# A change to a kernel

A Trainium2 kernel in Tile. Each change is traced through the code before it is run; then its result is given, and at the end why.

## The inputs

From the reference program:

~~~python
D_MODEL = 1024
BATCH = 1
SEQ = 1024
DEPTH = 1
N_MIXERS = 2
D_FF = 4 * D_MODEL
EPS = 1e-6
GLA_HEADS = 4
GLA_DK = D_MODEL // 2
GLA_DV = D_MODEL
GLA_HEAD_K = GLA_DK // GLA_HEADS
GLA_HEAD_V = GLA_DV // GLA_HEADS
GLA_GATE_RANK = 16
GLA_GATE_NORM = 16.0
GLA_CHUNK = 64
GLA_IN = 2 * GLA_DK + 2 * GLA_DV + GLA_GATE_RANK
FOX_HEADS = 16
FOX_HEAD_DIM = D_MODEL // FOX_HEADS
FOX_BLOCK = 128
FOX_IN = 3 * D_MODEL + FOX_HEADS + D_MODEL
kernel_name = "gla_fox_interleaved_hybrid"
_drawn_inputs = setup_inputs
def setup_inputs(seed: int = 0) -> dict:
    key = jax.random.key(seed)
    ks = jax.random.split(key, 24)
    f32 = jnp.float32
    nrm = lambda k, shape, fan_in: jax.random.normal(k, shape, f32) * (fan_in ** -0.5)
    gain = lambda k, n: 1.0 + 0.05 * jax.random.normal(k, (n,), f32)
    return {
        "x": jax.random.normal(ks[0], (BATCH, SEQ, D_MODEL), f32),
        "l0_norm_mix": gain(ks[1], D_MODEL),
        "l0_w_in": nrm(ks[2], (D_MODEL, GLA_IN), D_MODEL),
        "l0_w_gk_up": nrm(ks[3], (GLA_GATE_RANK, GLA_DK), GLA_GATE_RANK),
        "l0_b_gk": 0.1 * jax.random.normal(ks[4], (GLA_DK,), f32),
        "l0_g_onorm": gain(ks[5], GLA_HEAD_V),
        "l0_w_out": nrm(ks[6], (GLA_DV, D_MODEL), GLA_DV),
        "l0_norm_ffn": gain(ks[7], D_MODEL),
        "l0_w_ff1": nrm(ks[8], (D_MODEL, D_FF), D_MODEL),
        "l0_w_ff2": nrm(ks[9], (D_FF, D_MODEL), D_FF),
        "l1_norm_mix": gain(ks[10], D_MODEL),
        "l1_w_in": nrm(ks[11], (D_MODEL, FOX_IN), D_MODEL),
        "l1_b_f": jax.random.uniform(ks[12], (FOX_HEADS,), f32, 1.0, 5.0),
        "l1_g_q": gain(ks[13], FOX_HEAD_DIM),
        "l1_g_k": gain(ks[14], FOX_HEAD_DIM),
        "l1_w_out": nrm(ks[15], (D_MODEL, D_MODEL), D_MODEL),
        "l1_norm_ffn": gain(ks[16], D_MODEL),
        "l1_w_ff1": nrm(ks[17], (D_MODEL, D_FF), D_MODEL),
        "l1_w_ff2": nrm(ks[18], (D_FF, D_MODEL), D_FF),
        "final_norm": gain(ks[19], D_MODEL),
    }
def setup_inputs(seed=0):
    import zlib
    import numpy as np
    out = dict(_drawn_inputs(seed))
    spreads = {}
    factors = {}
    for name, (base, spread) in spreads.items():
        noise = np.random.default_rng([zlib.crc32(name.encode()), seed]).standard_normal(out[name].shape)
        drawn = base * np.exp(spread * noise) if base else spread * noise
        out[name] = __import__('jax').numpy.asarray(drawn.astype(out[name].dtype))
    for name, factor in factors.items():
        out[name] = (out[name] * factor).astype(out[name].dtype)
    return out
~~~

## The kernel

This version passes the check below.

~~~python
from contextlib import ExitStack
import concourse.bass as bass
import concourse.tile as tile
from concourse import mybir
from concourse._compat import with_exitstack
from concourse.masks import make_identity
F32 = mybir.dt.float32
F32R = mybir.dt.float32r
BF16 = mybir.dt.bfloat16
U16 = mybir.dt.uint16
I32 = mybir.dt.int32
AF = mybir.ActivationFunctionType
ALU = mybir.AluOpType
P = 128
T = 1024
D = 1024
KT = D // P
TT = T // P
H = 4
DV = 256
FF = 4096
NF = FF // P
EPS = 1e-6
GN = 1.0 / 16.0
QS = 128.0 ** -0.5
MID = 63
LEVELS = (64, 32, 16, 8, 4, 2, 1)
RANGE = 960.0
def order_after(tc, inst, other):
    tc.add_manual_dep(
        inst.ins, other.ins.name,
        mybir.DependencyInfo(mybir.DependencyClass.Sync, mybir.DependencyReason.DATA),
        reason="memory of the earlier phase",
    )
def pairs(a, b, span=None):
    n, m = span or len(a), len(b)
    i = j = 0
    while i < len(a) or j < m:
        if j * n <= i * m and j < m or i == len(a):
            b[j]()
            j += 1
        else:
            a[i]()
            i += 1
@with_exitstack
def hybrid_trunk(ctx: ExitStack, tc: tile.TileContext, x, xT, w_head, w_r, w_gk, w_up,
                 w_out, w_ff1, w_ff2, vecs, g_fin, out):
    nc = tc.nc
    act, dve, pe, pool = nc.scalar, nc.vector, nc.tensor, nc.gpsimd
    sb = ctx.enter_context(tc.tile_pool(name="sb", bufs=1))
    ps = ctx.enter_context(tc.tile_pool(name="ps", bufs=1, space=bass.MemoryType.PSUM))
    act.preload_act_table_set("natural_log_exp_and_others")
    BUFS = dict(big=4, raw=2, w8=3, v8=2, qk=5, og=8, L=2, t4=3, at=1, t2=2, c4=2,
                S=1, Shl=1, on=2, wup=1, st=8, mm=5, gl=3)
    SHAPE = dict(big=[P, 8, 512], raw=[P, 1024], w8=[P, 2, 1024], v8=[P, 2, 1024], qk=[P, 1024],
                 og=[P, 1024], L=[P, 2, 512], t4=[P, 2, 512], at=[P, 512], t2=[P, 512],
                 c4=[P, 1024], S=[P, DV], Shl=[P, 2, DV], on=[P, DV], wup=[P, 512], st=[P, 8],
                 mm=[P, 512], gl=[P, 512])
    count = [0]
    def new(tag, dtype=F32):
        count[0] += 1
        pool_ = ps if tag in ("mm", "gl") else sb
        return pool_.tile(SHAPE[tag], dtype, tag=tag, bufs=BUFS[tag], name=f"{tag}{count[0]}")
    def f32(ap):
        return ap.bitcast(F32)
    def flat(ap):
        return ap.rearrange("p a b -> p (a b)")
    def mm(o, w, m, start, stop):
        pe.matmul(o, w, m, start=start, stop=stop)
    def mm3(o, whi, wlo, mhi, mlo, start, stop):
        mm(o, whi, mhi, start, False)
        mm(o, whi, mlo, False, False)
        mm(o, wlo, mhi, False, stop)
    def split(hi, lo, src):
        act.activation(hi, src, AF.Copy)
        dve.tensor_tensor(lo, src, f32(hi), op=ALU.subtract)
    vec = sb.tile([P, 30], F32, name="vec")
    nc.scalar.dma_start(vec[:, 0:22], vecs)
    g_mix, b_gk, g_on, g_ffn = vec[:, 0:8], vec[:, 8:12], vec[:, 12:14], vec[:, 14:22]
    one, eps, nb_gk = vec[:, 22:23], vec[:, 23:24], vec[:, 24:28]
    pool.memset(one, 1.0)
    pool.memset(eps, EPS)
    pool.tensor_scalar(nb_gk, b_gk, -1.0, None, op0=ALU.mult)
    ident = sb.tile([P, P], F32, name="ident")
    make_identity(nc, ident)
    ones = sb.tile([P, P], F32, name="ones")
    pool.memset(ones, 1.0)
    cmask = sb.tile([P, 1, P], F32, name="cmask")
    pool.memset(cmask, 1.0)
    pool.affine_select(cmask[:, 0, :], cmask[:, 0, :], [[1, P]], ALU.is_ge, 0.0, base=0, channel_multiplier=-1)
    top = sb.tile([P, 8 * H], F32, name="top")
    def rstd_of(y, ss, n, cnt):
        st = new("st")
        a, t = st[:, 0:n], new("st")[:, 0:n]
        act.activation(y, ss, AF.Ln, scale=1.0 / cnt, bias=eps)
        act.activation(y, y, AF.Exp, scale=-0.5)
        dve.tensor_scalar(a, ss, 1.0 / cnt, EPS, op0=ALU.mult, op1=ALU.add)
        dve.tensor_tensor(t, y, y, op=ALU.mult)
        dve.scalar_tensor_tensor(t, t, -0.5, a, op0=ALU.mult, op1=ALU.mult)
        dve.scalar_tensor_tensor(y, t, 1.5, y, op0=ALU.add, op1=ALU.mult)
    def bc(ap, shape):
        return ap.to_broadcast(shape)
    def unit(src, tag="w8", cuts=1):
        raw = new("raw")
        hl = new(tag, F32R)
        with tc.high_priority():
            n = 1024 // cuts
            for c in range(cuts):
                cs = slice(c * n, (c + 1) * n)
                nc.sync.dma_start(raw[:, cs], src[:, cs])
                split(hl[:, 0, cs], hl[:, 1, cs], raw[:, cs])
        return hl
    def run(general):
        stat = {n: sb.tile([P, w], F32, tag=n, bufs=1, name=f"{n}{int(general)}")
                for n, w in dict(ss1=8, rstd1=8, ss2=8, rstd2=8, ss3=16, rstd3=8).items()}
        ss1, rstd1, ss2, rstd2, ss3, rstd3 = (stat[n] for n in ("ss1", "rstd1", "ss2", "rstd2", "ss3", "rstd3"))
        xs = [[new("big", F32R) for hl in range(2)] for hf in range(2)]
        def X(hf, hl, kt):
            return xs[hf][hl][:, kt, :]
        def xtok(t, hl, kt):
            return xs[t // 4][hl][:, kt, (t % 4) * P:(t % 4) * P + P]
        def load_x(kt):
            raw = new("og")
            g = g_mix[:, kt:kt + 1]
            for hf in range(2):
                r = raw[:, hf * 512:(hf + 1) * 512]
                if kt == 0:
                    nc.scalar.dma_start(r, xT[kt * P:(kt + 1) * P, hf * 512:(hf + 1) * 512])
                elif hf == 0:
                    nc.scalar.dma_start(raw, xT[kt * P:(kt + 1) * P, :])
                dve.tensor_scalar(X(hf, 0, kt), r, g, None, op0=ALU.mult)
                dve.scalar_tensor_tensor(X(hf, 1, kt), r, g, f32(X(hf, 0, kt)), op0=ALU.mult, op1=ALU.subtract)
        pq = [new("mm") for _ in range(2)]
        pk = [new("mm") for _ in range(2)]
        pv = [new("mm")] + [new("gl") for _ in range(3)]
        u = None
        for kt in range(KT):
            if kt % 2 == 0:
                u = unit(w_head[0, kt // 2], cuts=2 if kt == 0 else 1)
            load_x(kt)
            w = [u[:, hl, (kt % 2) * 512:(kt % 2) * 512 + 512] for hl in range(2)]
            st, sp = kt == 0, kt == KT - 1
            for hf in range(2):
                for o, c0 in ((pq, 0), (pk, P)):
                    mm3(o[hf], w[0][:, c0:c0 + P], w[1][:, c0:c0 + P], X(hf, 0, kt), X(hf, 1, kt), st, sp)
                for t in range(4 * hf, 4 * hf + 4):
                    o = pv[t // 2][:, (t % 2) * DV:(t % 2) * DV + DV]
                    mm3(o, xtok(t, 0, kt), xtok(t, 1, kt), w[0][:, 256:512], w[1][:, 256:512],
                        st and t % 2 == 0, sp and t % 2 == 1)
        for t in range(TT):
            xr = new("og")
            nc.sync.dma_start(xr, x[t * P:(t + 1) * P, :])
            act.activation(xr, xr, AF.Square, accum_out=ss1[:, t:t + 1])
        rstd_of(rstd1, ss1, 8, D)
        rbc = new("c4")
        for hf in range(2):
            dg = new("t2")
            pb = new("mm")
            for c in range(4):
                cs = slice(c * P, c * P + P)
                dve.tensor_scalar(dg[:, cs], ident, rstd1[:, hf * 4 + c:hf * 4 + c + 1], None, op0=ALU.mult)
                mm(pb[:, cs], ones, dg[:, cs], True, True)
            act.activation(rbc[:, hf * 512:(hf + 1) * 512], pb, AF.Copy)
        def half(hf):
            return slice(hf * 512, hf * 512 + 512)
        def evac_q(dst, hf, p_, scale):
            if scale is None:
                dve.tensor_tensor(dst[:, half(hf)], p_, rbc[:, half(hf)], op=ALU.mult)
            else:
                dve.scalar_tensor_tensor(dst[:, half(hf)], p_, scale, rbc[:, half(hf)], op0=ALU.mult, op1=ALU.mult)
        def evac_v(v8, t, p_):
            c = t % 4
            dst = [v8[:, hl, c * DV:(c + 1) * DV] for hl in range(2)]
            act.activation(dst[0], p_, AF.Copy, scale=rstd1[:, t:t + 1])
            dve.scalar_tensor_tensor(dst[1], p_, rstd1[:, t:t + 1], f32(dst[0]), op0=ALU.mult, op1=ALU.subtract)
        q, k, A, v, og = {}, {}, {}, {}, {}
        q[0], k[0] = new("qk"), new("qk")
        for hf in range(2):
            evac_q(q[0], hf, pq[hf], QS)
            evac_q(k[0], hf, pk[hf], None)
        for hf in range(2):
            v[0, hf] = new("v8", F32R)
            for t in range(4 * hf, 4 * hf + 4):
                evac_v(v[0, hf], t, pv[t // 2][:, (t % 2) * DV:(t % 2) * DV + DV])
        wgr = new("og")
        nc.sync.dma_start(wgr[:, 0:128], w_gk)
        wgs = new("og", F32R)
        wgr3 = wgr[:, 0:128].rearrange("p (k r) -> p k r", r=16)
        wgs5 = wgs.rearrange("p (k g b r) -> p k g b r", k=8, g=4, b=2)
        for g in range(4):
            split(wgs5[:, :, g, 0, :], wgs5[:, :, g, 1, :], wgr3)
        wur = new("og")
        for g in range(8):
            nc.sync.dma_start(wur[g * 16:(g + 1) * 16, 0:512], w_up)
        wus = new("wup", F32R)
        act.activation(wus, wur[:, 0:512], AF.Copy)
        for r0 in (32, 96):
            rs = slice(r0, r0 + 32)
            dve.tensor_tensor(wus[rs, :], wur[rs, 0:512], f32(wus[rs, :]), op=ALU.subtract)
        gk = new("c4", F32R)
        for hf in range(2):
            pg = new("mm")
            for kt in range(KT):
                for hl in range(2):
                    mm(pg, wgs[:, kt * P:(kt + 1) * P], X(hf, hl, kt), kt == 0 and hl == 0, kt == KT - 1 and hl == 1)
            tg = new("t2")
            dve.tensor_tensor(tg, pg, rbc[:, half(hf)], op=ALU.mult)
            act.activation(gk[:, half(hf)], tg, AF.Copy)
            dve.tensor_tensor(gk[64:128, half(hf)], tg[64:128, :], f32(gk[64:128, half(hf)]), op=ALU.subtract)
        ops = {}
        state = {}
        def gate(h, hf):
            if hf == 0:
                A[h] = new("qk")
            zp = new("gl")
            mm(zp, wus[:, h * P:(h + 1) * P], gk[:, half(hf)], True, True)
            l, r = new("t2"), new("t2")
            act.activation(l, zp, AF.Abs, bias=b_gk[:, h:h + 1])
            act.activation(l, l, AF.Exp, scale=-1.0)
            act.activation(l, l, AF.Ln, bias=one)
            act.activation(r, zp, AF.Relu, scale=-1.0, bias=nb_gk[:, h:h + 1])
            dve.tensor_tensor(r, r, l, op=ALU.add)
            ah = A[h][:, half(hf)]
            for c in range(4):
                cs = slice(c * P, c * P + P)
                dve.tensor_tensor_scan(ah[:, cs], ones, r[:, cs], 0.0, op0=ALU.mult, op1=ALU.add)
        def chunks(ap):
            return ap.rearrange("p (c t) -> p c t", t=P)
        def prep_fast(h, hf):
            a = chunks(A[h][:, half(hf)])
            L = new("L")
            lq, lk = L[:, 0, :], L[:, 1, :]
            dve.tensor_tensor(chunks(lq), a, bc(a[:, :, MID:MID + 1], [P, 4, P]), op=ALU.subtract)
            act.activation(lk, lq, AF.Exp, scale=GN)
            act.activation(lq, lq, AF.Exp, scale=-GN)
            e = state[h, hf] = new("st")
            e3 = e.rearrange("p (b c) -> p b c", b=2)
            act.activation(e3[:, 0, :].unsqueeze(2), a[:, :, MID:MID + 1], AF.Exp, scale=-GN)
            pool.tensor_copy(e3[:, 1, :].unsqueeze(2), chunks(lq)[:, :, P - 1:P])
            pool.tensor_copy(top[:, 8 * h + 4 * hf:8 * h + 4 * hf + 4].unsqueeze(2), a[:, :, P - 1:P])
            dve.tensor_tensor(lq, lq, q[h][:, half(hf)], op=ALU.mult)
            dve.tensor_tensor(lk, lk, k[h][:, half(hf)], op=ALU.mult)
            dp = new("gl")
            for c in range(4):
                cs = slice(c * P, c * P + P)
                mm(dp[:, cs], lk[:, cs], lq[:, cs], True, True)
            at = new("at")
            dve.tensor_tensor(chunks(at), chunks(dp), bc(cmask, [P, 4, P]), op=ALU.mult)
            finish_prep(h, hf, at, lq, lk)
        def finish_prep(h, hf, at, lq, lk):
            ah, qb, kd = (new("t4", F32R) for _ in range(3))
            split(ah[:, 0, :], ah[:, 1, :], at)
            split(qb[:, 0, :], qb[:, 1, :], lq)
            kp = new("gl")
            for c in range(4):
                cs = slice(c * P, c * P + P)
                pe.transpose(kp[:, cs], lk[:, cs], ident)
            split(kd[:, 0, :], kd[:, 1, :], kp)
            ops[h, hf] = ah, qb, kd
        def prep_general(h, hf):
            a = A[h][:, half(hf)]
            qh, kh = q[h][:, half(hf)], k[h][:, half(hf)]
            at = new("at")
            pool.memset(at, 0.0)
            dp = new("gl")
            for c in range(4):
                cs = slice(c * P, c * P + P)
                mm(dp[:, cs], kh[:, cs], qh[:, cs], True, True)
            dve.copy_predicated(chunks(at), bc(ident.bitcast(I32).unsqueeze(1), [P, 4, P]), chunks(dp))
            for s in LEVELS:
                nb = 64 // s
                L = new("L")
                lq, lk = L[:, 0, :], L[:, 1, :]
                a3 = a.rearrange("p (n t) -> p n t", t=2 * s)
                d3 = lq.rearrange("p (n t) -> p n t", t=2 * s)
                q3 = qh.rearrange("p (n t) -> p n t", t=2 * s)
                dve.tensor_tensor(d3, a3, bc(a3[:, :, s - 1:s], [P, 4 * nb, 2 * s]), op=ALU.subtract)
                act.activation(d3[:, :, s:], d3[:, :, s:], AF.Exp, scale=-GN)
                act.activation(d3[:, :, :s], d3[:, :, :s], AF.Exp, scale=GN)
                dve.tensor_tensor(lk, lq, kh, op=ALU.mult)
                dve.tensor_tensor(d3[:, :, s:], d3[:, :, s:], q3[:, :, s:], op=ALU.mult)
                lp = new("gl")
                for c in range(4):
                    mm(lp[:, c * 64:(c + 1) * 64], lk[:, c * P:(c + 1) * P], d3[:, c * nb:(c + 1) * nb, s:], True, True)
                a4 = at.rearrange("p (c n t) -> p c n t", c=4, t=2 * s)[:, :, :, s:]
                m4 = bc(level_mask[s].bitcast(U16).rearrange("p o (n t) -> p o n t", t=s), [P, 4, nb, s])
                dve.copy_predicated(a4, m4, lp[:, 0:256].rearrange("p (c n t) -> p c n t", c=4, t=s))
            L = new("L")
            lq, lk = L[:, 0, :], L[:, 1, :]
            act.activation(lq, a, AF.Exp, scale=-GN)
            e = state[h, hf] = new("st")
            e3 = e.rearrange("p (b c) -> p b c", b=2)
            pool.memset(e3[:, 0, :], 1.0)
            pool.tensor_copy(e3[:, 1, :].unsqueeze(2), chunks(lq)[:, :, P - 1:P])
            dve.tensor_tensor(lq, lq, qh, op=ALU.mult)
            dve.tensor_tensor(chunks(lk), chunks(a), bc(chunks(a)[:, :, P - 1:P], [P, 4, P]), op=ALU.subtract)
            act.activation(lk, lk, AF.Exp, scale=GN)
            dve.tensor_tensor(lk, lk, kh, op=ALU.mult)
            finish_prep(h, hf, at, lq, lk)
        def chunk(h, c):
            hf, cc = c // 4, c % 4
            (ah, qb, kd), v8 = ops[h, hf], v[h, hf]
            ks = slice(cc * P, cc * P + P)
            vs = slice(cc * DV, cc * DV + DV)
            o_, s_ = new("gl"), None
            o = o_[:, 0:DV]
            if c > 0:
                S = state[h, "S"]
                mm3(o, qb[:, 0, ks], qb[:, 1, ks], S[:, 0, :], S[:, 1, :], True, False)
            mm3(o, ah[:, 0, ks], ah[:, 1, ks], v8[:, 0, vs], v8[:, 1, vs], c == 0, True)
            if c < TT - 1:
                s_ = o_[:, DV:2 * DV]
                mm3(s_, kd[:, 0, ks], kd[:, 1, ks], v8[:, 0, vs], v8[:, 1, vs], True, True)
                e = state[h, hf].rearrange("p (b c) -> p b c", b=2)
                if general:
                    g_here, g_next = e[:, 1, cc:cc + 1], None
                else:
                    en = state[h, (c + 1) // 4].rearrange("p (b c) -> p b c", b=2)
                    g_here, g_next = state.get((h, "g")), new("st")[:, 0:1]
                    pool.tensor_tensor(g_next, e[:, 1, cc:cc + 1], en[:, 0, (c + 1) % 4:(c + 1) % 4 + 1], op=ALU.mult)
                    state[h, "g"] = g_next
                if c == 0:
                    state[h, "Z"] = new("S")
                    dve.tensor_copy(state[h, "Z"], s_)
                else:
                    dve.scalar_tensor_tensor(state[h, "Z"], state[h, "Z"], g_here, s_, op0=ALU.mult, op1=ALU.add)
                S = state[h, "S"] = new("Shl", F32R)
                Z = state[h, "Z"]
                if general:
                    split(S[:, 0, :], S[:, 1, :], Z)
                else:
                    act.activation(S[:, 0, :], Z, AF.Copy, scale=g_next)
                    dve.scalar_tensor_tensor(S[:, 1, :], Z, g_next, f32(S[:, 0, :]), op0=ALU.mult, op1=ALU.subtract)
            if c == 0:
                og[2 * h], og[2 * h + 1] = new("og"), new("og")
            ss = new("st")
            on = new("on")
            act.activation(on, o, AF.Square, accum_out=ss[:, 0:1])
            rstd_of(ss[:, 1:2], ss[:, 0:1], 1, DV)
            act.activation(on, o, AF.Copy, scale=ss[:, 1:2])
            tp = new("gl")
            for j in range(2):
                pe.transpose(tp[:, j * P:(j + 1) * P], on[:, j * P:(j + 1) * P], ident)
            for j in range(2):
                act.activation(og[2 * h + j][:, c * P:(c + 1) * P], tp[:, j * P:(j + 1) * P], AF.Copy,
                               scale=g_on[:, j:j + 1])
        prep = prep_general if general else prep_fast
        def gla_steps(h):
            res = [lambda hf=hf: gate(h, hf) for hf in range(2)]
            if not general:
                res += [lambda hf=hf: prep(h, hf) for hf in range(2)]
            for hf in range(2):
                if general:
                    res.append(lambda hf=hf: prep(h, hf))
                res += [lambda c=c: chunk(h, c) for c in range(4 * hf, 4 * hf + 4)]
            return res
        def proj(u, hf):
            p_ = new("mm")
            for kt in range(KT):
                ws = slice(kt * P, (kt + 1) * P)
                mm3(p_, u[:, 0, ws], u[:, 1, ws], X(hf, 0, kt), X(hf, 1, kt), kt == 0, kt == KT - 1)
            return p_
        def q_steps(h):
            box = {}
            def go(which, hf):
                if hf == 0:
                    box["u"] = unit(w_head[h, which])
                    (q, k)[which][h] = new("qk")
                evac_q((q, k)[which][h], hf, proj(box["u"], hf), (QS, None)[which])
            return [lambda w=w, hf=hf: go(w, hf) for w in range(2) for hf in range(2)]
        def v_steps(h):
            box = {}
            def go(t):
                if t == 0:
                    box["u"] = [unit(w_head[h, 2]), unit(w_head[h, 3])]
                if t % 4 == 0:
                    v[h, t // 4] = new("v8", F32R)
                p_ = new("mm")
                for kt in range(KT):
                    u = box["u"][kt // 4]
                    ws = slice((kt % 4) * DV, (kt % 4 + 1) * DV)
                    mm3(p_[:, 0:DV], xtok(t, 0, kt), xtok(t, 1, kt), u[:, 0, ws], u[:, 1, ws], kt == 0, kt == KT - 1)
                evac_v(v[h, t // 4], t, p_[:, 0:DV])
            return [lambda t=t: go(t) for t in range(TT)]
        def r_steps(h):
            box = {}
            def go(j, hf):
                if hf == 0:
                    box[j] = unit(w_r[2 * h + j])
                rr, e = new("t2"), new("t2")
                dve.tensor_tensor(rr, proj(box[j], hf), rbc[:, half(hf)], op=ALU.mult)
                act.activation(e, rr, AF.Exp, scale=-1.0)
                act.activation(e, e, AF.Ln, bias=one)
                act.activation(e, e, AF.Exp, scale=-1.0)
                dve.tensor_tensor(rr, rr, e, op=ALU.mult)
                o = og[2 * h + j][:, half(hf)]
                box["last"] = dve.tensor_tensor(o, o, rr, op=ALU.mult)
                return box["last"]
            return [lambda j=j, hf=hf: go(j, hf) for hf in range(2) for j in range(2)]
        pairs(gla_steps(0), q_steps(1) + v_steps(1))
        pairs(gla_steps(1), q_steps(2) + r_steps(0) + v_steps(2))
        pairs(gla_steps(2), q_steps(3) + r_steps(1) + v_steps(3))
        pairs(gla_steps(3), r_steps(2))
        last = [f() for f in r_steps(3)][1]
        ogs = [[new("big", F32R) for hl in range(2)] for hf in range(2)]
        for hf in range(2):
            for i in range(8):
                split(ogs[hf][0][:, i, :], ogs[hf][1][:, i, :], og[i][:, half(hf)])
        x1 = {}
        wtags = ["w8", "w8", "w8", "v8", "v8"]
        wn = [0]
        def unit2(src):
            wn[0] += 1
            return unit(src, wtags[(wn[0] - 1) % 5])
        def out_proj(hf, dh, units):
            for c in range(4):
                t = hf * 4 + c
                if t not in x1:
                    x1[t] = new("qk") if t < 5 else flat(new("L" if t < 7 else "t4"))
                    order_after(tc, nc.sync.dma_start(x1[t], x[t * P:(t + 1) * P, :]), last)
                p_ = new("mm")
                ks = slice(c * P, c * P + P)
                for kt in range(KT):
                    u = units[kt // 2]
                    ws = slice((kt % 2) * 512, (kt % 2) * 512 + 512)
                    mm3(p_, ogs[hf][0][:, kt, ks], ogs[hf][1][:, kt, ks], u[:, 0, ws], u[:, 1, ws],
                        kt == 0, kt == KT - 1)
                xd = x1[t][:, half(dh)]
                dve.tensor_tensor(xd, p_, xd, op=ALU.add)
        x1t = {}
        def X1(hf, hl, kt):
            if hf == 0:
                return x1t[0, hl, kt // 2][:, half(kt % 2)]
            return x1t[1, hl][:, kt, :]
        def norm2(hf):
            xn = []
            for c in range(4):
                t = hf * 4 + c
                xt = flat(new("t4")) if c < 2 else new("c4")
                act.activation(xt, x1[t], AF.Square, accum_out=ss2[:, t:t + 1])
                rstd_of(rstd2[:, t:t + 1], ss2[:, t:t + 1], 1, D)
                dve.tensor_scalar(xt, x1[t], rstd2[:, t:t + 1], None, op0=ALU.mult)
                xn.append(xt)
            for kt in range(KT):
                if hf == 0 and kt % 2 == 0:
                    x1t[0, 0, kt // 2], x1t[0, 1, kt // 2] = new("og", F32R), new("og", F32R)
                elif hf == 1 and kt == 0:
                    x1t[1, 0], x1t[1, 1] = new("big", F32R), new("big", F32R)
                p_ = new("gl")
                for c in range(4):
                    pe.transpose(p_[:, c * P:(c + 1) * P], xn[c][:, kt * P:(kt + 1) * P], ident)
                hi, lo = X1(hf, 0, kt), X1(hf, 1, kt)
                act.activation(hi, p_, AF.Copy, scale=g_ffn[:, kt:kt + 1])
                dve.scalar_tensor_tensor(lo, p_, g_ffn[:, kt:kt + 1], f32(hi), op0=ALU.mult, op1=ALU.subtract)
        wo0 = [unit2(w_out[i]) for i in range(4)]
        out_proj(0, 0, wo0)
        wo1 = [unit2(w_out[4 + i]) for i in range(4)]
        out_proj(0, 1, wo1)
        norm2(0)
        out_proj(1, 1, wo1)
        wo0 = [unit2(w_out[i]) for i in range(4)]
        out_proj(1, 0, wo0)
        norm2(1)
        gfin = None
        NB = NF // 2
        for b in range(NB):
            u1 = [unit2(w_ff1[2 * b + f]) for f in range(2)]
            a = new("big", F32R).rearrange("p (f l h) t -> p f l h t", f=2, l=2)
            for hf in range(2):
                for f in range(2):
                    p_ = new("mm")
                    for kt in range(KT):
                        ws = slice(kt * P, (kt + 1) * P)
                        mm3(p_, u1[f][:, 0, ws], u1[f][:, 1, ws], X1(hf, 0, kt), X1(hf, 1, kt), kt == 0, kt == KT - 1)
                    r = new("t2" if (2 * hf + f) % 3 != 2 else "at")
                    act.activation(r, p_, AF.Relu)
                    dve.tensor_tensor(r, r, r, op=ALU.mult)
                    split(a[:, f, 0, hf, :], a[:, f, 1, hf, :], r)
            u2 = [unit2(w_ff2[2 * b + f]) for f in range(2)]
            if b == NB - 1:
                gfin = new("c4")
                nc.sync.dma_start(gfin, g_fin)
            for t in range(TT):
                ks = slice((t % 4) * P, (t % 4) * P + P)
                y = flat(new("t4")) if b == NB - 1 else None
                for dh in range(2):
                    p_ = new("mm")
                    for f in range(2):
                        mm3(p_, a[:, f, 0, t // 4, ks], a[:, f, 1, t // 4, ks],
                            u2[f][:, 0, half(dh)], u2[f][:, 1, half(dh)], f == 0, f == 1)
                    xd = x1[t][:, half(dh)]
                    dve.tensor_tensor(xd, p_, xd, op=ALU.add)
                    if b == NB - 1:
                        act.activation(y[:, half(dh)], xd, AF.Square, accum_out=ss3[:, 2 * t + dh:2 * t + dh + 1])
                if b == NB - 1:
                    ss = ss3[:, 2 * t:2 * t + 1]
                    dve.tensor_tensor(ss, ss, ss3[:, 2 * t + 1:2 * t + 2], op=ALU.add)
                    rstd_of(rstd3[:, t:t + 1], ss, 1, D)
                    for dh in range(2):
                        dve.scalar_tensor_tensor(y[:, half(dh)], x1[t][:, half(dh)], rstd3[:, t:t + 1],
                                                 gfin[:, half(dh)], op0=ALU.mult, op1=ALU.mult)
                        nc.sync.dma_start(out[t * P:(t + 1) * P, half(dh)], y[:, half(dh)])
    run(False)
    over = new("st")
    dve.tensor_reduce(over[:, 0:1], top, axis=mybir.AxisListType.X, op=ALU.max)
    dve.tensor_scalar(over[:, 1:2], over[:, 0:1], RANGE, None, op0=ALU.is_gt)
    pf = new("gl")
    mm(pf[:, 0:1], ones, over[:, 1:2], True, True)
    flag = sb.tile([P, 1], I32, name="flag")
    dve.tensor_copy(flag, pf[:, 0:1])
    go_general = nc.values_load(flag[0:1, 0:1], min_val=0, max_val=P)
    with tc.If(go_general > 0):
        level_mask = {}
        masks = new("on").bitcast(BF16)
        pool.memset(masks, 1.0)
        for n, s in enumerate(LEVELS):
            nb = 64 // s
            m = masks[:, n * 64:(n + 1) * 64].unsqueeze(1)
            mv = m.rearrange("p o (b t) -> p (o b) t", t=s)
            pool.affine_select(mv, mv, [[-2 * s, nb], [0, s]], ALU.is_ge, 0.0, base=0, channel_multiplier=1)
            pool.affine_select(mv, mv, [[2 * s, nb], [0, s]], ALU.is_ge, 0.0, base=s - 1, channel_multiplier=-1)
            level_mask[s] = m
        run(True)
def lay_out(inputs):
    import numpy as np
    def f(name):
        return np.asarray(inputs[name])
    x = f("x").reshape(T, D)
    w_in = f("l0_w_in")
    wq, wk, wv, wr, wg = (w_in[:, a:b] for a, b in ((0, 512), (512, 1024), (1024, 2048), (2048, 3072), (3072, 3088)))
    def stat(w):
        return w.reshape(KT, P, -1).transpose(1, 0, 2)
    w_head = np.empty((H, 4, P, 1024), np.float32)
    h0 = np.concatenate([wq[:, :P], wk[:, :P], wv[:, :DV]], axis=1)
    w_head[0] = h0.reshape(4, 2, P, 512).transpose(0, 2, 1, 3).reshape(4, P, 1024)
    for h in range(1, H):
        w_head[h, 0] = stat(wq[:, h * P:(h + 1) * P]).reshape(P, 1024)
        w_head[h, 1] = stat(wk[:, h * P:(h + 1) * P]).reshape(P, 1024)
        w_head[h, 2:] = wv[:, h * DV:(h + 1) * DV].reshape(2, 4, P, DV).transpose(0, 2, 1, 3).reshape(2, P, 1024)
    w_r = wr.reshape(KT, P, 8, P).transpose(2, 1, 0, 3).reshape(8, P, 1024)
    w_out = f("l0_w_out").reshape(4, 2, P, 2, 512).transpose(3, 0, 2, 1, 4).reshape(8, P, 1024)
    w_ff1 = f("l0_w_ff1").reshape(KT, P, NF, P).transpose(2, 1, 0, 3).reshape(NF, P, 1024)
    w_ff2 = f("l0_w_ff2").reshape(NF, P, 1024)
    vecs = np.concatenate([f("l0_norm_mix").reshape(8, P).T, f("l0_b_gk").reshape(4, P).T,
                           f("l0_g_onorm").reshape(2, P).T, f("l0_norm_ffn").reshape(8, P).T], axis=1)
    arrays = dict(
        x=x, xT=x.T, w_head=w_head, w_r=w_r, w_gk=stat(wg).reshape(P, 128), w_up=f("l0_w_gk_up"),
        w_out=w_out, w_ff1=w_ff1, w_ff2=w_ff2, vecs=vecs,
        g_fin=np.broadcast_to(f("final_norm").reshape(1, D), (P, D)),
    )
    return {n: np.ascontiguousarray(a) for n, a in arrays.items()}
def kernel(**inputs):
    import concourse.bacc as bacc
    from concourse.bass_utils import run_bass_kernel_spmd
    arrays = lay_out(inputs)
    nc = bacc.Bacc("TRN2", target_bir_lowering=False, num_devices=1)
    args = {n: nc.dram_tensor(f"in_{n}", a.shape, mybir.dt.from_np(a.dtype), kind="ExternalInput").ap()
            for n, a in arrays.items()}
    args["out"] = nc.dram_tensor("out_y", (T, D), F32, kind="ExternalOutput").ap()
    with tile.TileContext(nc) as tc:
        hybrid_trunk(tc, **args)
    r = run_bass_kernel_spmd(nc, [{f"in_{n}": a for n, a in arrays.items()}], core_ids=[0])
    return r.results[0]["out_y"].reshape(1, T, D)
~~~

## The check

Each version is built for the chip and then run in the instruction-level simulator with its race detector on. The run must end, and the outputs must be finite and agree with the reference within bounds. A version can fail by a data race, a semaphore race, a deadlock, NaN or inf, wrong values, a read of memory that it has not written, or a refusal by the build. The simulator fills memory that was never written with NaN and refuses most reads of bytes that still belong to an earlier tile. Tile gives a tile its slot at its first write; tiles of one tag take their slots in the order in which the code first writes them, while other ready work may be reordered; a deadlock over slots is found when the kernel is built.

## Change 1, to the kernel above

~~~diff
--- before.py
+++ after.py
@@ -50,10 +50,10 @@
     sb = ctx.enter_context(tc.tile_pool(name="sb", bufs=1))
     ps = ctx.enter_context(tc.tile_pool(name="ps", bufs=1, space=bass.MemoryType.PSUM))
     act.preload_act_table_set("natural_log_exp_and_others")
-    BUFS = dict(big=4, raw=2, w8=3, v8=2, qk=5, og=8, L=2, t4=3, at=1, t2=2, c4=2,
-                S=1, Shl=1, on=2, wup=1, st=8, mm=5, gl=3)
+    BUFS = dict(big=4, raw=2, w8=3, v8=2, qk=5, og=8, L=2, t4=3, at=1, t2=1, c4=2,
+                S=1, Shl=1, on=2, wup=1, st=8, mm=4, gl=4)
     SHAPE = dict(big=[P, 8, 512], raw=[P, 1024], w8=[P, 2, 1024], v8=[P, 2, 1024], qk=[P, 1024],
-                 og=[P, 1024], L=[P, 2, 512], t4=[P, 2, 512], at=[P, 512], t2=[P, 512],
+                 og=[P, 1024], L=[P, 2, 512], t4=[P, 2, 512], at=[P, 512], t2=[P, 2, 512],
                  c4=[P, 1024], S=[P, DV], Shl=[P, 2, DV], on=[P, DV], wup=[P, 512], st=[P, 8],
                  mm=[P, 512], gl=[P, 512])
     count = [0]
@@ -90,13 +90,15 @@
     pool.affine_select(cmask[:, 0, :], cmask[:, 0, :], [[1, P]], ALU.is_ge, 0.0, base=0, channel_multiplier=-1)
     top = sb.tile([P, 8 * H], F32, name="top")
     def rstd_of(y, ss, n, cnt):
-        st = new("st")
-        a, t = st[:, 0:n], new("st")[:, 0:n]
+        m, t = new("st")[:, 0:n], new("st")[:, 0:n]
         act.activation(y, ss, AF.Ln, scale=1.0 / cnt, bias=eps)
         act.activation(y, y, AF.Exp, scale=-0.5)
-        dve.tensor_scalar(a, ss, 1.0 / cnt, EPS, op0=ALU.mult, op1=ALU.add)
-        dve.tensor_tensor(t, y, y, op=ALU.mult)
-        dve.scalar_tensor_tensor(t, t, -0.5, a, op0=ALU.mult, op1=ALU.mult)
+        dve.tensor_scalar(m, ss, -0.5 / cnt, -0.5 * EPS, op0=ALU.mult, op1=ALU.add)
+        if n == 1:
+            dve.scalar_tensor_tensor(t, y, y, m, op0=ALU.mult, op1=ALU.mult)
+        else:
+            dve.tensor_tensor(t, y, y, op=ALU.mult)
+            dve.tensor_tensor(t, t, m, op=ALU.mult)
         dve.scalar_tensor_tensor(y, t, 1.5, y, op0=ALU.add, op1=ALU.mult)
     def bc(ap, shape):
         return ap.to_broadcast(shape)
@@ -125,19 +127,19 @@
             for hf in range(2):
                 r = raw[:, hf * 512:(hf + 1) * 512]
                 if kt == 0:
-                    nc.scalar.dma_start(r, xT[kt * P:(kt + 1) * P, hf * 512:(hf + 1) * 512])
+                    nc.sync.dma_start(r, xT[kt * P:(kt + 1) * P, hf * 512:(hf + 1) * 512])
                 elif hf == 0:
-                    nc.scalar.dma_start(raw, xT[kt * P:(kt + 1) * P, :])
+                    nc.sync.dma_start(raw, xT[kt * P:(kt + 1) * P, :])
                 dve.tensor_scalar(X(hf, 0, kt), r, g, None, op0=ALU.mult)
                 dve.scalar_tensor_tensor(X(hf, 1, kt), r, g, f32(X(hf, 0, kt)), op0=ALU.mult, op1=ALU.subtract)
         pq = [new("mm") for _ in range(2)]
         pk = [new("mm") for _ in range(2)]
-        pv = [new("mm")] + [new("gl") for _ in range(3)]
+        pv = [new("gl") for _ in range(4)]
         u = None
         for kt in range(KT):
+            load_x(kt)
             if kt % 2 == 0:
                 u = unit(w_head[0, kt // 2], cuts=2 if kt == 0 else 1)
-            load_x(kt)
             w = [u[:, hl, (kt % 2) * 512:(kt % 2) * 512 + 512] for hl in range(2)]
             st, sp = kt == 0, kt == KT - 1
             for hf in range(2):
@@ -154,7 +156,7 @@
         rstd_of(rstd1, ss1, 8, D)
         rbc = new("c4")
         for hf in range(2):
-            dg = new("t2")
+            dg = new("t2")[:, 0, :]
             pb = new("mm")
             for c in range(4):
                 cs = slice(c * P, c * P + P)
@@ -203,7 +205,7 @@
             for kt in range(KT):
                 for hl in range(2):
                     mm(pg, wgs[:, kt * P:(kt + 1) * P], X(hf, hl, kt), kt == 0 and hl == 0, kt == KT - 1 and hl == 1)
-            tg = new("t2")
+            tg = new("t2")[:, 0, :]
             dve.tensor_tensor(tg, pg, rbc[:, half(hf)], op=ALU.mult)
             act.activation(gk[:, half(hf)], tg, AF.Copy)
             dve.tensor_tensor(gk[64:128, half(hf)], tg[64:128, :], f32(gk[64:128, half(hf)]), op=ALU.subtract)
@@ -214,7 +216,8 @@
                 A[h] = new("qk")
             zp = new("gl")
             mm(zp, wus[:, h * P:(h + 1) * P], gk[:, half(hf)], True, True)
-            l, r = new("t2"), new("t2")
+            lr = new("t2")
+            l, r = lr[:, 0, :], lr[:, 1, :]
             act.activation(l, zp, AF.Abs, bias=b_gk[:, h:h + 1])
             act.activation(l, l, AF.Exp, scale=-1.0)
             act.activation(l, l, AF.Ln, bias=one)
@@ -240,6 +243,9 @@
             pool.tensor_copy(top[:, 8 * h + 4 * hf:8 * h + 4 * hf + 4].unsqueeze(2), a[:, :, P - 1:P])
             dve.tensor_tensor(lq, lq, q[h][:, half(hf)], op=ALU.mult)
             dve.tensor_tensor(lk, lk, k[h][:, half(hf)], op=ALU.mult)
+            ops[h, hf] = lq, lk
+        def scores_fast(h, hf):
+            lq, lk = ops[h, hf]
             dp = new("gl")
             for c in range(4):
                 cs = slice(c * P, c * P + P)
@@ -334,40 +340,55 @@
             if c == 0:
                 og[2 * h], og[2 * h + 1] = new("og"), new("og")
             ss = new("st")
-            on = new("on")
+            on = ops["on", c % 2] = new("on")
             act.activation(on, o, AF.Square, accum_out=ss[:, 0:1])
             rstd_of(ss[:, 1:2], ss[:, 0:1], 1, DV)
             act.activation(on, o, AF.Copy, scale=ss[:, 1:2])
+        def chunk_out(h, c):
+            on = ops["on", c % 2]
             tp = new("gl")
             for j in range(2):
                 pe.transpose(tp[:, j * P:(j + 1) * P], on[:, j * P:(j + 1) * P], ident)
             for j in range(2):
                 act.activation(og[2 * h + j][:, c * P:(c + 1) * P], tp[:, j * P:(j + 1) * P], AF.Copy,
                                scale=g_on[:, j:j + 1])
-        prep = prep_general if general else prep_fast
         def gla_steps(h):
-            res = [lambda hf=hf: gate(h, hf) for hf in range(2)]
-            if not general:
-                res += [lambda hf=hf: prep(h, hf) for hf in range(2)]
-            for hf in range(2):
-                if general:
-                    res.append(lambda hf=hf: prep(h, hf))
-                res += [lambda c=c: chunk(h, c) for c in range(4 * hf, 4 * hf + 4)]
-            return res
-        def proj(u, hf):
-            p_ = new("mm")
-            for kt in range(KT):
+            if general:
+                return [[lambda: gate(h, 0)], [lambda: gate(h, 1)]] + [
+                    f for hf in range(2) for f in
+                    [[lambda hf=hf: prep_general(h, hf)]] +
+                    [[lambda c=c: chunk(h, c), lambda c=c: chunk_out(h, c)] for c in range(4 * hf, 4 * hf + 4)]]
+            return [[lambda: gate(h, 0), lambda: gate(h, 1)],
+                    [lambda: prep_fast(h, 0)],
+                    [lambda: scores_fast(h, 0), lambda: prep_fast(h, 1)],
+                    [lambda: chunk(h, 0)],
+                    [lambda: chunk(h, 1), lambda: chunk_out(h, 0)],
+                    [lambda: chunk(h, 2), lambda: chunk_out(h, 1)],
+                    [lambda: chunk(h, 3), lambda: chunk_out(h, 2)],
+                    [lambda: scores_fast(h, 1), lambda: chunk_out(h, 3)],
+                    [lambda: chunk(h, 4)],
+                    [lambda: chunk(h, 5), lambda: chunk_out(h, 4)],
+                    [lambda: chunk(h, 6), lambda: chunk_out(h, 5)],
+                    [lambda: chunk(h, 7), lambda: chunk_out(h, 6)],
+                    [lambda: chunk_out(h, 7)]]
+        def proj(box, u, hf, part):
+            if part == 0:
+                box["p"] = new("mm")
+            for kt in range(4 * part, 4 * part + 4):
                 ws = slice(kt * P, (kt + 1) * P)
-                mm3(p_, u[:, 0, ws], u[:, 1, ws], X(hf, 0, kt), X(hf, 1, kt), kt == 0, kt == KT - 1)
-            return p_
+                mm3(box["p"], u[:, 0, ws], u[:, 1, ws], X(hf, 0, kt), X(hf, 1, kt), kt == 0, kt == KT - 1)
+            return box["p"]
         def q_steps(h):
             box = {}
-            def go(which, hf):
-                if hf == 0:
+            def go(which, hf, part):
+                if hf == 0 and part == 0:
                     box["u"] = unit(w_head[h, which])
                     (q, k)[which][h] = new("qk")
-                evac_q((q, k)[which][h], hf, proj(box["u"], hf), (QS, None)[which])
-            return [lambda w=w, hf=hf: go(w, hf) for w in range(2) for hf in range(2)]
+                p_ = proj(box, box["u"], hf, part)
+                if part == 1:
+                    evac_q((q, k)[which][h], hf, p_, (QS, None)[which])
+            return [lambda w=w, hf=hf, part=part: go(w, hf, part)
+                    for w in range(2) for hf in range(2) for part in range(2)]
         def v_steps(h):
             box = {}
             def go(t):
@@ -384,24 +405,39 @@
             return [lambda t=t: go(t) for t in range(TT)]
         def r_steps(h):
             box = {}
-            def go(j, hf):
-                if hf == 0:
+            def go(j, hf, part):
+                if hf == 0 and part == 0:
                     box[j] = unit(w_r[2 * h + j])
-                rr, e = new("t2"), new("t2")
-                dve.tensor_tensor(rr, proj(box[j], hf), rbc[:, half(hf)], op=ALU.mult)
-                act.activation(e, rr, AF.Exp, scale=-1.0)
-                act.activation(e, e, AF.Ln, bias=one)
-                act.activation(e, e, AF.Exp, scale=-1.0)
-                dve.tensor_tensor(rr, rr, e, op=ALU.mult)
-                o = og[2 * h + j][:, half(hf)]
-                box["last"] = dve.tensor_tensor(o, o, rr, op=ALU.mult)
-                return box["last"]
-            return [lambda j=j, hf=hf: go(j, hf) for hf in range(2) for j in range(2)]
-        pairs(gla_steps(0), q_steps(1) + v_steps(1))
-        pairs(gla_steps(1), q_steps(2) + r_steps(0) + v_steps(2))
-        pairs(gla_steps(2), q_steps(3) + r_steps(1) + v_steps(3))
-        pairs(gla_steps(3), r_steps(2))
-        last = [f() for f in r_steps(3)][1]
+                p_ = proj(box, box[j], hf, part)
+                if part == 1:
+                    re = new("t2")
+                    rr, e = re[:, 0, :], re[:, 1, :]
+                    dve.tensor_tensor(rr, p_, rbc[:, half(hf)], op=ALU.mult)
+                    act.activation(e, rr, AF.Exp, scale=-1.0)
+                    act.activation(e, e, AF.Ln, bias=one)
+                    act.activation(e, e, AF.Exp, scale=-1.0)
+                    dve.tensor_tensor(rr, rr, e, op=ALU.mult)
+                    o = og[2 * h + j][:, half(hf)]
+                    return dve.tensor_tensor(o, o, rr, op=ALU.mult)
+            return [lambda j=j, hf=hf, part=part: go(j, hf, part)
+                    for hf in range(2) for j in range(2) for part in range(2)]
+        def all_of(fs):
+            return lambda: [f() for f in fs]
+        vs = {h: v_steps(h) for h in range(1, H)}
+        fill = {0: q_steps(1) + vs[1][:4],
+                1: vs[1][4:] + q_steps(2) + r_steps(0) + vs[2][:4],
+                2: vs[2][4:] + q_steps(3) + r_steps(1) + vs[3][:4],
+                3: vs[3][4:] + r_steps(2)}
+        for h in range(H):
+            pairs([all_of(fs) for fs in gla_steps(h)], fill[h])
+        last = [f() for f in r_steps(3)][3]
+        if not general:
+            over = new("st")
+            dve.tensor_reduce(over[:, 0:1], top, axis=mybir.AxisListType.X, op=ALU.max)
+            dve.tensor_scalar(over[:, 1:2], over[:, 0:1], RANGE, None, op0=ALU.is_gt)
+            pf = new("gl")
+            mm(pf[:, 0:1], ones, over[:, 1:2], True, True)
+            dve.tensor_copy(flag, pf[:, 0:1])
         ogs = [[new("big", F32R) for hl in range(2)] for hf in range(2)]
         for hf in range(2):
             for i in range(8):
@@ -467,12 +503,13 @@
             u1 = [unit2(w_ff1[2 * b + f]) for f in range(2)]
             a = new("big", F32R).rearrange("p (f l h) t -> p f l h t", f=2, l=2)
             for hf in range(2):
+                rs = new("t2" if hf == 0 else "t4")
                 for f in range(2):
                     p_ = new("mm")
                     for kt in range(KT):
                         ws = slice(kt * P, (kt + 1) * P)
                         mm3(p_, u1[f][:, 0, ws], u1[f][:, 1, ws], X1(hf, 0, kt), X1(hf, 1, kt), kt == 0, kt == KT - 1)
-                    r = new("t2" if (2 * hf + f) % 3 != 2 else "at")
+                    r = rs[:, f, :]
                     act.activation(r, p_, AF.Relu)
                     dve.tensor_tensor(r, r, r, op=ALU.mult)
                     split(a[:, f, 0, hf, :], a[:, f, 1, hf, :], r)
@@ -482,7 +519,7 @@
                 nc.sync.dma_start(gfin, g_fin)
             for t in range(TT):
                 ks = slice((t % 4) * P, (t % 4) * P + P)
-                y = flat(new("t4")) if b == NB - 1 else None
+                y = new("og") if b == NB - 1 else None
                 for dh in range(2):
                     p_ = new("mm")
                     for f in range(2):
@@ -500,14 +537,8 @@
                         dve.scalar_tensor_tensor(y[:, half(dh)], x1[t][:, half(dh)], rstd3[:, t:t + 1],
                                                  gfin[:, half(dh)], op0=ALU.mult, op1=ALU.mult)
                         nc.sync.dma_start(out[t * P:(t + 1) * P, half(dh)], y[:, half(dh)])
+    flag = sb.tile([P, 1], I32, name="flag")
     run(False)
-    over = new("st")
-    dve.tensor_reduce(over[:, 0:1], top, axis=mybir.AxisListType.X, op=ALU.max)
-    dve.tensor_scalar(over[:, 1:2], over[:, 0:1], RANGE, None, op0=ALU.is_gt)
-    pf = new("gl")
-    mm(pf[:, 0:1], ones, over[:, 1:2], True, True)
-    flag = sb.tile([P, 1], I32, name="flag")
-    dve.tensor_copy(flag, pf[:, 0:1])
     go_general = nc.values_load(flag[0:1, 0:1], min_val=0, max_val=P)
     with tc.If(go_general > 0):
         level_mask = {}
~~~

### Trace

1. The diff in order.
- `BUFS`: `t2` 2→1, `mm` 5→4, `gl` 3→4. `SHAPE`: `t2` becomes `[P, 2, 512]`.
- `rstd_of`: -0.5 folded into `m`; one fused op when `n == 1`. Two `st` tiles as before.
- `load_x`: DMAs move from the scalar queue to sync, and the call comes before `unit`.
- `pv`: four `gl` tiles instead of one `mm` and three `gl`.
- `dg`, `tg`: plane 0 of a `t2` tile. `gate`: `l`, `r` are the two planes of one tile.
- `prep_fast` is cut in two; `scores_fast` takes `lq, lk` through `ops`.
- `chunk` is cut in two; `on` is carried by `ops["on", c % 2]`.
- `gla_steps`, `proj`, `q_steps`, `r_steps`: finer steps, new interleaving, `vs` spread over two heads, `last` index 3.
- The overflow flag is computed inside `run(False)`; the `flag` tile is made before it.
- FFN: `rs` on `t2` or `t4`; final `y` on `og`.

2. PSUM total. `mm` 4 and `gl` 4, each `[P, 512]` fp32 = 2048 bytes = one bank, gives 8 banks, as 5+3 did. SBUF: `t2` goes from 2×2048 to 1×4096 bytes. There is no growth in either memory.

3. `rstd_of`. `m = -0.5*ss/cnt - 0.5*EPS`, which equals -0.5·a. For `n == 1`, `(y*y)*m` with `y` as a [P, 1] pointer scalar in SBUF; a legal operand. For `n == 8`, two tensor ops give the same product. Then `(t + 1.5)*y`, unchanged. Values agree with the old form.

4. Does the head projection fit its PSUM slots? `pq` takes two `mm` slots, `pk` two, `pv` four `gl` slots. At kt=0 all eight are first written; at kt=7 all eight hold finished sums. Eight banks are held, and `mm` is full: 4 of 4. `pv[t//2]` packs t=0,1 to 6,7 with `start` only at even t, as before. The matmuls themselves are in order.

5. What is the next `mm` tile, and who frees a slot for it? After `rstd_of(rstd1, ss1, 8, D)` the unchanged loop has `pb = new("mm")`, first written by `mm(pb[:, cs], ones, dg[:, cs], True, True)` with c=0, hf=0. It needs one of the four `mm` slots. Their holders:
- `pq[0]`: last accessor `evac_q(q[0], 0, pq[0], QS)`.
- `pk[0]`: last accessor `evac_q(k[0], 0, pk[0], None)`.
- `pq[1]`, `pk[1]`: the same with hf=1.

6. Can any of those reads happen before `pb`? `evac_q` is `dve.scalar_tensor_tensor(dst[:, half(hf)], p_, scale, rbc[:, half(hf)], ...)`, or `tensor_tensor(..., p_, rbc[:, half(hf)], ...)`. Both read `rbc`. Half 0 of `rbc` is written only by `act.activation(rbc[:, hf * 512:(hf + 1) * 512], pb, AF.Copy)` at hf=0, half 1 by the same line at hf=1. So:
- the first write of `pb` (hf=0) waits for the release of one of `pq`, `pk`;
- that release waits for an `evac_q`;
- `evac_q` with hf=0 waits for `rbc` half 0, which comes from `pb`; with hf=1 it waits for the second `pb`, which as a later tile of the same tag comes after the first.

This closes a cycle with no member that other ready work can free.

7. How did the earlier counts escape this? There `mm=5` held `pq`, `pk` and `pv[0]`. `pv[0]` is released by `evac_v` for t=0 and 1, which reads `rstd1[:, t:t + 1]` and not `rbc`. Those two evacuations could be scheduled ahead of `pb`, although they are written later. With `pv = [new("gl") for _ in range(4)]` the early release goes to `gl`, and `pb` does not draw on `gl`. The tags are separate slot sets, so a free `gl` bank does not help. The exit was removed by the pair of edits.

8. Does tracing stop with another error before slots are given? `flag` is assigned before `run(False)`, and `top`, `RANGE` and `ones` exist there. `last = [f() for f in r_steps(3)][3]` is hf=0, j=1, part=1, which does return the instruction. `all_of` wraps each inner list. `rs[:, f, :]` and `lr[:, 0, :]` match shape `[P, 2, 512]`. `level_mask` is bound before `run(True)`. No refusal is visible.

9. The new pipeline for heads. `lq, lk` of half 0 and half 1 occupy the two `L` slots; `scores_fast(h, 0)` precedes `prep_fast(h, 1)`, and `scores_fast(h, 1)` comes before the next head. `t4` holds `ah, qb, kd` = 3 of 3; the second set starts after `chunk(h, 3)`, the last reader of the first. `on` alternates over two slots: `chunk(h, 2)` needs the slot of chunk 0, whose `chunk_out(h, 0)` is one step earlier. No cycle there.

10. `w8` and `v8`. The two units of `vs[1]` stay live over the end of head 0; `vs[1][4:]` opens head 1's fill, before `q_steps(2)` asks for its unit, so 3 slots suffice. `v[1, 0]` takes the slot of `v[0, 0]`, whose last reader is `chunk(0, 3)`, which does not wait on head 1.

11. `t2` with one slot. `dg` for hf=0 is released by its four matmuls into `pb`, so its release also hangs on step 6, but adds no separate fault. In `r_steps` `new("t2")` comes only at part 1 and is finished in that step; `gate` likewise.

12. FFN and end. `rs` on `t4` shares 3 slots with `x1[7]`, leaving two. `y` on `og` is first written after the last block's `X1(0, ...)` matmuls, which release all eight `og` tiles of `x1t[0]`. These close.

13. Weighing. One fault is certain on every schedule: `pb` needs an `mm` slot, all four are held by `pq` and `pk`, and their only readers need the `rbc` that `pb` produces. It lies at the start of `run(False)`, and a slot deadlock is found when the kernel is built, before any value is computed. The rest traced clean. The forecast is a deadlock over the `mm` slots, reported by the build.

Verdict before the run: it deadlocks (chance of passing: 3 in 100).

### Result

The version deadlocked.

~~~text
DeadlockException: Deadlock detected!
Tile t242_501 (needed by I-503, InstTensorScalarPtr from kernel.py::163) is waiting for a slot of tag 't2' of pool 'sb' (bufs=1); all of that tag's slots are held by t240_490.
Tile mm41_491 (needed by I-493, InstMatmult from kernel.py::69) is waiting for a slot of tag 'mm' of pool 'ps' (bufs=4); all of that tag's slots are held by mm5_89, mm6_90, mm7_91, mm8_92.
Tile w8133_967 (needed by I-969, InstActivation from kernel.py::75) is waiting for a slot of tag 'w8' of pool 'sb' (bufs=3); all of that tag's slots are held by w8131_962, w858_604, w896_787.
Tile raw205_1464 (needed by I-1466, InstDMACopy from kernel.py::112) is waiting for a slot of tag 'raw' of pool 'sb' (bufs=2); all of that tag's slots are held by raw132_966, raw182_1347.
If the tiles on a line above must be live at the same time, raise bufs= for their tag or give some of them another tag.
  line 591, in kernel: with tile.TileContext(nc) as tc:
~~~

## Trying a fix

Steps 5 to 7 found it: mm41 is `pb`; mm5 to mm8 are `pq` and `pk`, filling bufs=4. t242, the second `dg`, waits behind t240 in turn. `pb` must draw on `gl`, where `evac_v` can free `pv[0]` without `rbc`.

~~~diff
--- before.py
+++ after.py
@@ -158,5 +158,5 @@
         for hf in range(2):
             dg = new("t2")[:, 0, :]
-            pb = new("mm")
+            pb = new("gl")
             for c in range(4):
                 cs = slice(c * P, c * P + P)
~~~

`pv[0]` is released by `evac_v` for t=0 and 1, which needs only `rstd1` and a free `v8` slot, so the first `pb` gets a bank and `rbc` follows; `pq` and `pk` then drain. PSUM stays at eight banks. The escape still relies on later-written ready work being scheduled early, as the passing kernel did. The `w8` and `raw` waits look like consequences; a fault hidden in the new head pipeline remains the main risk. Chance of passing: 88 in 100.

The patched version passed the check.

The pass confirms that `pb` on `gl` ends the deadlock and that no second fault stops this check; the patched version was not run on a chip. The patch cures the fault: it adds no wait besides slot reuse and keeps the change's slot counts. Only `pb` needed mending. "must draw on `gl`" is too strong: the passing kernel kept `pb` on `mm`, with five slots and `pv[0]` in one.

## Why change 1 failed

The rule comes from the stated allocator behaviour and the message: a tile needs a slot of its own tag at its first write, and free slots of another tag do not help. Before the change, `pv[0]` shared the tag of `pb` and had a reader, `evac_v`, that needed no `rbc`; that reader protected these lines.

On a chip. The build stops while the instructions are being ordered, so no program exists and nothing reaches a chip.

The trace in hindsight. The forecast of a deadlock over the `mm` slots was right. Steps 5 and 6 decided it by listing the four holders and their dependence on `rbc`. Step 7 explained why the earlier counts had escaped. Step 5 calls the loop around `pb` unchanged, but its `dg` line had changed; the `pb` line itself had not, so the conclusion stands.

The message also bears out step 11's remark that the release of `dg` hangs on the same knot. The trace did not forecast that `w8` and `raw` waits would be reported as well; the pass shows that they were no separate fault.

The failing build did not get far enough to test steps 9, 10 and 12 on `L`, `t4`, `on`, `w8`, `v8` and `og`. The patched version passed, so those tags cause no failure in this check. The trace named no second fault, and none showed.

To carry over. When a change cuts a tag's `bufs` or moves tiles between tags, list what holds each slot at the next tile's first write. Check that for at least one holder every remaining access can finish without waiting on the new tile, whether for a value computed from it or for a slot queued behind it.
